# A change to a kernel

A Trainium2 kernel in raw Bass. Each change is traced through the code before it is run; then its result is given, and at the end why.

## The inputs

From the reference program:

~~~python
D_MODEL = 1024
BATCH = 1
SEQ = 256
DEPTH = 2
N_MIXERS = 2
N_CONV_LAYERS = (DEPTH + 1) // 2
N_MLA_LAYERS = DEPTH // 2
N_DENSE_LAYERS = (DEPTH + 1) // 2
N_MOE_LAYERS = DEPTH // 2
CONV_WIDTH = 3
N_HEADS = 8
QK_NOPE_DIM = 128
QK_ROPE_DIM = 64
QK_HEAD_DIM = QK_NOPE_DIM + QK_ROPE_DIM
V_HEAD_DIM = 128
Q_LORA_RANK = 384
KV_LORA_RANK = 256
ROPE_THETA = 10000.0
Q_BLOCK = 128
D_FF_DENSE = 2816
N_EXPERTS = 8
TOP_K = 2
D_FF_EXPERT = 2048
EPS = 1e-6
DEPTH_2 = 1
CHUNK = 64
MEM_LEN = 256
FOX_HEADS = 8
FOX_HEAD_DIM = 64
FOX_WIDTH = FOX_HEADS * FOX_HEAD_DIM
POOL_WIDTH = D_MODEL - FOX_WIDTH
POOL_WINDOWS = (2, 4, 8, 16)
POOL_GROUPS = len(POOL_WINDOWS)
POOL_GROUP_DIM = POOL_WIDTH // POOL_GROUPS
IN_COLS = 3 * FOX_WIDTH + POOL_WIDTH + FOX_HEADS
MEM_HEADS = 4
MEM_HEAD_DIM = 128
MEM_WIDTH = MEM_HEADS * MEM_HEAD_DIM
D_FF = ((-(-8 * D_MODEL // 3) + 255) // 256) * 256
_drawn_inputs = setup_inputs
def setup_inputs(seed=0):
    out = dict(first_inputs(seed))
    for name, value in second_inputs(seed + 1).items():
        if name != "x":
            out[name + "_2"] = value
    return out
def setup_inputs(seed=0):
    import zlib
    import numpy as np
    out = dict(_drawn_inputs(seed))
    spreads = {}
    factors = {'mla_q_a_norm': 8.0,
     'mla_kv_a_norm': 6.504,
     'mla_q_norm': 8.0,
     'mla_k_norm': 7.701,
     'g_q_fox_2': 6.218,
     'g_k_fox_2': 8.0,
     'g_mem_q_2': 8.0,
     'g_mem_kv_2': 8.0,
     'g_q_mem_2': 8.0,
     'g_k_mem_2': 8.0,
     'g_ffn_2': 8.0}
    for name, (base, spread) in spreads.items():
        noise = np.random.default_rng([zlib.crc32(name.encode()), seed]).standard_normal(out[name].shape)
        drawn = base * np.exp(spread * noise) if base else spread * noise
        out[name] = __import__('jax').numpy.asarray(drawn.astype(out[name].dtype))
    for name, factor in factors.items():
        out[name] = (out[name] * factor).astype(out[name].dtype)
    return out
~~~

## The kernel

This version passes the check below. Parts that the changes do not touch are left out, as marked.

~~~python
from contextlib import ExitStack
import concourse.bass as bass
import numpy as np
from concourse import mybir
P = 128
F32 = mybir.dt.float32
F32R = mybir.dt.float32r
I32 = mybir.dt.int32
ALU = mybir.AluOpType
ACT = mybir.ActivationFunctionType
AX = mybir.AxisListType
D = 1024
KD = D // P
T = 2
S = T * P
HALF = 512
EPS = 1e-6
FF = 2816
KF = FF // P
FF_GROUPS = [(i * HALF, min(HALF, FF - i * HALF)) for i in range(-(-FF // HALF))]
CHUNK = 2048
# ... lines 22 to 27 stand in the diff
Q_RANK, KV_RANK = 384, 256
KQ, KKV = Q_RANK // P, KV_RANK // P
DOWN_COLS = Q_RANK + KV_RANK + ROPE
E = 8
FE = 2048
GU_CHUNKS = 2 * KD
QUARTERS = FE // HALF
EXPERT_CHUNKS = GU_CHUNKS + FE // (2 * P)
SLOT_ROWS = E * P
FOX_HEADS, FOX_DIM = 8, 64
FOX = FOX_HEADS * FOX_DIM
# ... lines 39 to 52 left out
C_IDENT, C_MASK, C_BEFORE, C_UPTO, C_ONES, C_IOTA, C_FREQ, C_TIE, C_ASIDE, C_SEL = np.cumsum(
    [0, P, P, P, P, P, P, ROPE // 2, E, 2 * T]).tolist()
C_END = C_SEL + FOX_HEADS * P
def shape_constants():
# ... lines 57 to 72 left out
    for g, w in enumerate(WINDOWS):
# ... lines 74 to 79 left out
GAINS = [
# ... lines 81 to 83 left out
GAIN_AT = {name: sum(n for _, n in GAINS[:i]) for i, (name, _) in enumerate(GAINS)}
N_GAINS = sum(n for _, n in GAINS)
def weight_stream(A):
    def rows(w, k0, kn, c0, n):
        return w[k0 * P:(k0 + kn) * P, c0:c0 + n].rearrange("(k p) n -> p k n", p=P)
# ... lines 89 to 94 stand in the diff
        out = []
        for c0, n in FF_GROUPS:
            out += tall(tag + "_up", gate, KD, gate_at + c0, n) + tall(tag + "_up", up, KD, up_at + c0, n)
        return out + wide(tag + "_down", down, KF)
# ... lines 99 to 105 stand in the diff
        w, n = A["mla_w_down"][0], DOWN_COLS // 2
        first += [("mla_down", rows(w, k0, 4, q * n, n), 4, n) for k0 in (0, 4)]
    for q in range(2):
        first.append(("mla_ukv", rows(A["mla_w_ukv"][0], 0, KKV, q * D, D), KKV, D))
    for q in range(UQ_GROUPS):
        first.append(("mla_uq", rows(A["mla_w_uq"][0], 0, KQ, q * 2 * QK, 2 * QK), KQ, 2 * QK))
    first += wide("mla_out", A["mla_w_o"][0], KD)
    last = []
    for q in range(4):
        last += tall("fox_in", A["w_in_2"][0], KD, q * HALF, HALF)
    for q in range(2):
        last += tall("mem_kv", A["w_mem_kv_2"][0], KD, q * HALF, HALF)
    last += wide("fox_out", A["w_out_2"][0], KD)
    last += tall("mem_q", A["w_mem_q_2"][0], KD, 0, HALF)
# ... lines 120 to 122 left out
    return first, last
def by_half(j):
    return j // 2 % 2, 2 * (j // 4) + j % 2
def expert_chunk(A, e, c, down_by_half):
# ... lines 127 to 130 left out
    if down_by_half:
        half, q = by_half(j)
        v = w[bass.ds(e, 1), 4 * q * P:4 * (q + 1) * P, half * HALF:(half + 1) * HALF]
        return v.rearrange("e (p i) n -> p (e i) n", i=4), 4, HALF
    v = w[bass.ds(e, 1), 2 * j * P:2 * (j + 1) * P, :]
    return v.rearrange("e (p i) n -> p e (i n)", i=2), 1, 2 * D
def build(nc, A, out, upto=None):
    slots_in = nc.dram_tensor("moe_slots_in", (SLOT_ROWS + 2 * S, D), F32, kind="Internal").ap()
    slots_out = nc.dram_tensor("moe_slots_out", (E, P, D), F32, kind="Internal").ap()
    first, last = weight_stream(A)
    start_of = {}
    for chunks in (first, last):
        for i, c in enumerate(chunks):
            start_of.setdefault(c[0], i)
    MOE0 = len(first)
    PARTS = ["conv", "ffn1", "mla", "moe", "fox", "mem", "ffn2"]
    parts = PARTS if upto is None else PARTS[:PARTS.index(upto) + 1]
    with ExitStack() as ctx:
        sems = {}
        def sem(name):
            if name not in sems:
                sems[name] = ctx.enter_context(nc.semaphore(name))
            return sems[name]
# ... lines 154 to 161 left out
        xT_hi = sb("xT_hi", [P, KD, S], F32R)
        xT_lo = sb("xT_lo", [P, KD, S], F32R)
        junk = sb("junk", [P, T, D], mybir.dt.bfloat16)
        const = sb("const", [P, C_END])
        gain = sb("gain", [P, N_GAINS])
# ... lines 167 to 181 left out
        cos2 = sb("cos2", [P, T, 2, ROPE // 2])
        sin = sb("sin", [P, T, ROPE // 2])
        nsin = sb("nsin", [P, T, ROPE // 2])
        overflow = sb("overflow", [1, 1], I32)
        ident = const[:, C_IDENT:C_IDENT + P]
# ... lines 187 to 198 left out
        region(gain_rows=[P, P], conv_c=[P, T, HALF], conv_v=[P, T, HALF], conv_b=[P, T, HALF],
               conv_t=[P, S], conv_y=[P, 4, S],
               yT_hi=([P, KD, S], F32R), yT_lo=([P, KD, S], F32R), vT=[P, KD, S + 2],
               angle=[P, 2, T, ROPE // 2], turns=[P, T, ROPE // 2])
        angle, turns = M["angle"], M["turns"]
# ... lines 204 to 238 left out
        bank = [ctx.enter_context(nc.psum_tensor(f"bank{i}", [P, HALF], F32)) for i in range(8)]
        block = ctx.enter_context(nc.Block())
        class Stream:
            def __init__(self, tag, chunks):
                self.chunks = chunks
                self.landed = [sem(f"{tag}_landed{i}") for i in range(RING)]
                self.high, self.low, self.used = sem(tag + "_high"), sem(tag + "_low"), sem(tag + "_used")
            def size(self, i):
                return self.chunks[i][2] * self.chunks[i][3] if i < len(self.chunks) else CHUNK
        W1, W2 = Stream("w1", first), Stream("w2", last)
# ... lines 249 to 258 left out
        def load_expert(c, e, first, view, k, n):
            slot = c % EXPERT_RING
            if first and c < RING:
                nc.sync.wait_ge(W1.low, MOE0 + c - RING + 1)
            elif first and c < EXPERT_RING:
# ... lines 264 to 272 left out
        def split_high(i, e, stream):
# ... lines 274 to 280 left out
            if i >= RING:
                nc.scalar.wait_ge(stream.used, i - RING + 1 + EXPERT_CHUNKS * e)
            nc.scalar.activation(w_hi[:, slot, :n], raw_of(i, stream)[:, :n], ACT.Copy).then_inc(stream.high, 1)
# ... lines 284 to 288 left out
        norm_parts = ["conv", "ffn1", "mla", "moe", "fox", "memkv", "mem", "ffn2"]
        per_norm, ffns = {p: 1 for p in norm_parts}, {"ffn1": 1, "ffn2": 1}
        heads = {"mla": HEADS, "fox": FOX_HEADS, "mem": MEM_HEADS}
        gives = {"xT_turned": (4, per_norm), "xT_high": (4, per_norm), "xT_low": (4, per_norm),
                 "squares": (T, per_norm), "root": (1, per_norm), "rinv": (1, per_norm),
                 "silu_done": (len(FF_GROUPS), ffns), "act_done": (len(FF_GROUPS), ffns),
                 "act_turned": (KF // 2, ffns), "act_high": (KF // 2, ffns), "act_low": (KF // 2, ffns),
                 "x_updated": (4, {p: 1 for p in PARTS}),
# ... lines 297 to 302 stand in the diff
            return times * sum(by[n] for n in names[:names.index(part)])
        class Splitter:
            def __init__(self, split, stream, end):
                self.split, self.stream, self.end, self.done = split, stream, end, 0
            def ahead(self, i):
                while self.done < min(i + AHEAD + 1, self.end):
                    self.split(self.done, 0, self.stream)
                    self.done += 1
        ENDS1 = MOE0 + AHEAD if "moe" in parts else min(MOE0, start_of.get({"conv": "ffn1_up", "ffn1": "mla_down"}.get(parts[-1], ""), MOE0))
        ENDS2 = {"moe": 0, "fox": start_of["mem_q"], "mem": start_of["ffn2_up"]}.get(parts[-1], len(last))
        x_ready = {"conv": (("loaded_x_left", 16), ("loaded_x_right", 16))} | {
            p: (("x_updated", before(p, "x_updated") - 2), ("x_updated", before(p, "x_updated"))) for p in PARTS[1:]}
        mem_ready = (("loaded_mem", 16), ("loaded_mem", 16))
        GAIN_OF = {"conv": "norm_mix0", "ffn1": "norm_ffn0", "mla": "norm_mix1", "moe": "norm_ffn1", "fox": "g_mix_2",
                   "mem": "g_mem_q", "ffn2": "g_ffn_2"}
        def g(name, k=0):
            return gain[:, GAIN_AT[name] + k:GAIN_AT[name] + k + 1]
# ... lines 320 to 325 left out
            if jobs == PUT_JOBS:
                return FIRST_PUT
            return FIRST_OVER - OVER_JOBS * E + OVER_JOBS * e
        def per_feature(c, n):
# ... lines 330 to 343 stand in the diff
                    sp.wait_ge(sem("moe_y"), 1 + e)
                    sp.dma_start(slots_out[bass.ds(e, 1), :, :].rearrange("e p d -> p (e d)"), M["y"][:, :])\
                        .then_inc(sem("moe_rows_stored"), 16)
                def load_rows(e):
                    sp.wait_ge(sem("moe_dispatched"), 16 * 2 * T)
                    sp.wait_ge(sem("moe_job"), GATHER_JOBS + TURNED_JOBS * (e - 1))
                    rows = slots_in[:SLOT_ROWS, :].rearrange("(e p) d -> e p d", p=P)
                    sp.dma_start(M["rows_in"][:, :], rows[bass.ds(e, 1), :, :].rearrange("e p d -> p (e d)"))\
                        .then_inc(sem("moe_rows_loaded"), 16)
                def expert(e, first):
                    for c in range(EXPERT_CHUNKS):
                        load_expert(c, e, first, *expert_chunk(A, e, c, False))
# ... lines 356 to 360 left out
                with sp.Fori(1, E - 1) as e:
# ... lines 362 to 366 left out
                sp.wait_ge(sem("overflow_known"), 1)
                over = sp.value_load(overflow[0:1, 0:1], min_val=0, max_val=1)
                with sp.If(over > 0):
                    with sp.Fori(0, E) as e:
                        for c in range(EXPERT_CHUNKS):
                            load_expert(E * EXPERT_CHUNKS + c, e, False, *expert_chunk(A, e, c, True))
                for i, (_, view, k, n) in enumerate(last[:ENDS2]):
                    if i < RING:
                        last_one = MOE0 + E * EXPERT_CHUNKS - EXPERT_RING + (i - MOE0) % RING
                        sp.wait_ge(W1.low, last_one + 1 + over * (E * EXPERT_CHUNKS))
                    load(i, W2, view, k, n)
            for half in range(2):
                sp.wait_ge(sem("x_updated"), before(parts[-1], "x_updated") + 2 * half + 2)
                cols = slice(half * HALF, (half + 1) * HALF)
                sp.dma_start(out[0, :, cols].rearrange("(t p) d -> p t d", p=P), x[:, :, cols])\
                    .then_inc(sem("stored"), 16)
            sp.wait_ge(sem("stored"), 32)
        @block.gpsimd
# ... lines 385 to 390 stand in the diff
            at = GAIN_AT
            rows = M["gain_rows"]
            def load_rows(name, src, n):
                pool.dma_start(rows[at[name]:at[name] + n, :], src).then_inc(sem("loaded_gains"), 16)
            def rows_of(v):
                return v.rearrange("(k p) -> k p", p=P)
            def load_pair(name, src):
                for half in (0, 1):
                    pool.dma_start(rows[at[name]:at[name] + 1, half * FOX_DIM:(half + 1) * FOX_DIM],
# ... lines 400 to 418 left out
            small(forget_w[:, :, :], A["w_in_2"][0][:, 3 * FOX + HALF:].rearrange("(k p) h -> p k h", p=P), "forget")
# ... lines 420 to 450 left out
                small(M["mem"][:, :, :], A["mem_2"][0].rearrange("(t p) d -> p t d", p=P), "mem")
                pool.wait_ge(W2.high, 4)
                small(M["bands"][:, :, :].rearrange("p g s -> p (g s)"), A["shape_bands"], "pool")
                small(M["w_pool"][:, :, :], A["w_pool_2"][0].rearrange("g c d -> c g d"), "pool")
# ... lines 455 to 460 stand in the diff
            def used(w, i):
                w.ahead(i)
                act.wait_ge(w.stream.used, i + 1)
            tables = 0
            def table(func):
                nonlocal tables
# ... lines 467 to 473 stand in the diff
                        k = 2 * b + j
                        ins = A_(hi[:, k, :], bank[4 + b][:, j * S:(j + 1) * S], ACT.Copy, scale=g(gname, k))
                    ins.then_inc(sem("xT_high"), 1)
# ... lines 477 to 480 left out
            def mean_square(p, src, ss, rt):
# ... lines 482 to 485 left out
                A_(rt[:, :], ss[:, :], ACT.Sqrt, bias=eps[:, :], scale=1.0 / D).then_inc(sem("root"), 1)
            def ffn(p, w):
                first_chunk, hi = start_of[p + "_up"], M[p + "_hi"]
                norm(p, x, x_ready[p], GAIN_OF[p], xT_hi, sumsq, root)
                act.wait_ge(sem("rinv"), before(p, "rinv") + 1)
                turned = 0
                def act_high(group):
                    nonlocal turned
                    for j in range(FF_GROUPS[group][1] // S):
                        act.wait_ge(sem("act_turned"), before(p, "act_turned") + turned + 1)
                        b = 4 + 2 * (group % 2) + j
                        A_(hi[:, 2 * turned:2 * turned + 2, :].rearrange("p k s -> p (k s)"), bank[b][:, :],
                           ACT.Copy).then_inc(sem("act_high"), 1)
                        turned += 1
                i = first_chunk
                for group, (_, n) in enumerate(FF_GROUPS):
                    parts_of = KD // (CHUNK // n) if CHUNK // n < KD else 1
                    used(w, i + parts_of - 1)
                    i += 2 * parts_of
                    if group:
                        act.wait_ge(sem("act_done"), before(p, "act_done") + group)
                    for t in range(T):
                        ins = A_(M[p + "_silu"][:, t, :n], bank[t][:, :n], ACT.Silu, scale=rinv[:, t:t + 1])
                    ins.then_inc(sem("silu_done"), 1)
                    if group:
                        act_high(group - 1)
# ... lines 512 to 514 left out
            def attention(p, n_heads, blocks, scale, turn, value_part, filler=None, turned=0):
                st, p_, pT = M[p + "_st"], M[p + "_p"], M[p + "_pT"]
                width = blocks[-1][1]
                def exps(h):
# ... lines 519 to 521 left out
                    for t, (a, b) in enumerate(blocks):
                        ins = A_(p_[:, h % 2, a:b], bank[SCORE_BANKS[p][h % 2]][:, a:b], ACT.Exp,
                                 bias=st[:, h % 2, 1, t:t + 1], scale=scale(t, h), accum_out=st[:, h % 2, 2, t:t + 1])
                    ins.then_inc(sem("exps_done"), 1)
                def copy_turned(h):
# ... lines 527 to 529 left out
                    A_(pT[:, h % 2, :], bank[7][:, :width], ACT.Copy).then_inc(sem("pT"), 1)
                def value_high(h):
                    act.wait_ge(sem("values_in_psum"), before(p, "values_in_psum") + h + 1)
                    dst, src = value_part(h, xT_hi)
                    A_(dst, src, ACT.Copy).then_inc(sem("value_high"), 1)
# ... lines 535 to 540 left out
                            stage(h)
            act.wait_ge(sem("zeroed"), 2)
            act.wait_ge(sem("gains_turned"), 1)
            A_(gain[:, :KD], bank[0][:, :KD], ACT.Copy).then_inc(sem("gains_ready"), 1)
# ... lines 545 to 562 stand in the diff
            def conv_v_turned(half):
                for j in range(2):
                    act.wait_ge(sem("conv_v_turned"), 2 * half + j + 1)
                    k = 4 * half + 2 * j
                    A_(M["vT"][:, k:k + 2, 2:], bank[4 + j][:, :].rearrange("p (k s) -> p k s", k=2),
                       ACT.Copy).then_inc(sem("conv_vT"), 1)
            def conv_high(half):
                act.wait_ge(sem("conv_y_done"), 4 * half + 4)
# ... lines 571 to 581 stand in the diff
            conv_v_turned(1)
            conv_high(1)
            w1.ahead(start_of["conv_out"] + 3)
            if "ffn1" in parts:
                ffn("ffn1", w1)
            if "mla" in parts:
                dn, q, kv, tmp = M["dn"], M["q"], M["kv"], M["tmp"]
                norm("mla", x, x_ready["mla"], GAIN_OF["mla"], xT_hi, sumsq, root)
                act.wait_ge(sem("rinv"), before("mla", "rinv") + 1)
                i, n = start_of["mla_down"], DOWN_COLS // 2
                def latents_high(b):
                    act.wait_ge(sem("mla_c_turned"), b + 1)
                    for at_, k in enumerate(LATENTS[b]):
                        gk = g("q_a", k) if k < KQ else g("kv_a", k - KQ)
                        ins = A_(M["cT_hi"][:, k, :], bank[4 + b][:, at_ * S:(at_ + 1) * S], ACT.Copy, scale=gk)
                    ins.then_inc(sem("mla_c_high"), 1)
                for j in range(2):
                    used(w1, i + 2 * j + 1)
                    for t in range(T):
                        ins = A_(dn[:, t, j * n:(j + 1) * n], bank[2 * j + t][:, :n], ACT.Copy,
                                 scale=rinv[:, t:t + 1])
                    ins.then_inc(sem("mla_dn"), 1)
                    w1.ahead(i + 3)
# ... lines 605 to 607 left out
                for t in range(T):
                    for j, (a, b) in enumerate(((0, Q_RANK), (Q_RANK, Q_RANK + KV_RANK))):
# ... lines 610 to 612 left out
                A_(M["c_root"][:, 0:2], M["c_ss"][:, 0:2], ACT.Sqrt, bias=eps[:, :], scale=1.0 / Q_RANK)
                A_(M["c_root"][:, 2:4], M["c_ss"][:, 2:4], ACT.Sqrt, bias=eps[:, :], scale=1.0 / KV_RANK)\
# ... lines 615 to 620 left out
                for pair in range(HEADS // 2):
                    w1.ahead(start_of["mla_ukv"] + pair // 2)
                    act.wait_ge(sem("mla_kv_done"), pair + 1)
                    for h in (2 * pair, 2 * pair + 1):
# ... lines 625 to 630 left out
                for t in range(T):
                    ins = A_(M["qk_root"][:, t, HEADS:], M["qk_ss"][:, t, HEADS:], ACT.Sqrt, bias=M["k_bias"][:, t:t + 1],
                             scale=1.0 / QK)
                ins.then_inc(sem("mla_qk_root"), 1)
                w1.ahead(start_of["mla_uq"])
                def turn(h):
# ... lines 637 to 640 left out
                    A_(M["qkT"][:, h % 2, S:], bank[4][:, S:], ACT.Copy, scale=g("k_nope")).then_inc(sem("mla_qkT"), 1)
                in_junk = D // QK
                for pair in range(UQ_GROUPS):
                    act.wait_ge(W1.used, start_of["mla_uq"] + pair + 1)
                    for t in range(T):
                        ins = A_(q[:, t, pair * 2 * QK:(pair + 1) * 2 * QK], bank[2 * (pair % 2) + t][:, :2 * QK], ACT.Copy,
                                 scale=M["c_rinv"][:, t:t + 1])
                    ins.then_inc(sem("mla_q_done"), 1)
                    act.wait_ge(sem("mla_q_done"), pair + 1)
# ... lines 650 to 666 left out
            if "moe" in parts:
                h_, rt, rc = M["h"], M["rt"], M["rc"]
                act.wait_ge(sem("loaded_router"), 16)
                A_(router_hi[:, :, :], router[:, :, :], ACT.Copy).then_inc(sem("router_high"), 1)
                norm("moe", x, x_ready["moe"], GAIN_OF["moe"], xT_hi, sumsq, root)
                A_(M["y"][:, :], const[:, :D], ACT.Copy, scale=0.0).then_inc(sem("moe_y"), 1)
# ... lines 673 to 676 left out
                def job_high(number, b, dst):
                    act.wait_ge(sem("moe_job"), number + 1)
                    A_(dst.rearrange("p k s -> p (k s)"), bank[b][:, :], ACT.Copy).then_inc(sem("moe_job_high"), 1)
# ... lines 680 to 683 left out
                def silu(e, number, quarter):
                    act.wait_ge(W1.used, MOE0 + KD + EXPERT_CHUNKS * e)
                    act.wait_ge(sem("moe_job"), number)
                    A_(M["e_act"][:, quarter, :], bank[quarter][:, :], ACT.Silu).then_inc(sem("moe_silu_done"), 1)
                def expert(e):
# ... lines 689 to 704 left out
                    act.wait_ge(W1.used, MOE0 + EXPERT_CHUNKS + EXPERT_CHUNKS * e)
# ... lines 706 to 709 left out
                def expert_put(e, n, number, job, last):
                    for c in range(EXPERT_CHUNKS):
# ... lines 712 to 718 left out
                        if c == 22:
                            act.wait_ge(W1.used, MOE0 + c + EXPERT_CHUNKS * e)
# ... lines 721 to 724 left out
                            A_(M["y"][:, :HALF], bank[0][:, :], ACT.Copy).then_inc(sem("moe_y"), 1)
                    act.wait_ge(W1.used, MOE0 + EXPERT_CHUNKS + EXPERT_CHUNKS * e)
                    A_(M["y"][:, HALF:], bank[1][:, :], ACT.Copy).then_inc(sem("moe_y"), 1)
                for half in range(2):
                    act.wait_ge(sem("moe_job"), half + 1)
                    for k in range(4 * half, 4 * half + 4):
                        ins = A_(M["gT_hi"][:, k, :], bank[6 + half][:, k % 4 * P:(k % 4 + 1) * P], ACT.Copy,
                                 scale=g("norm_ffn1", k))
# ... lines 733 to 746 left out
            if "fox" in parts:
                act.wait_ge(W1.used, MOE0 + E * EXPERT_CHUNKS + over * (E * EXPERT_CHUNKS))
# ... lines 749 to 752 left out
                A_(forget_hi[:, :, :], forget_w[:, :, :], ACT.Copy).then_inc(sem("forget_high"), 1)
                act.wait_ge(sem("rinv"), before("fox", "rinv") + 1)
                for j in range(2):
                    used(w2, 2 * j + 1)
                    for t in range(T):
                        ins = A_(z[:, t, j * HALF:(j + 1) * HALF], bank[2 * j + t][:, :], ACT.Copy,
                                 scale=rinv[:, t:t + 1])
# ... lines 760 to 774 left out
                for k in range(FOX_HEADS // 2):
# ... lines 776 to 778 left out
                    for half in range(2):
                        rows_ = slice(FOX_DIM * half, FOX_DIM * (half + 1))
                        A_(M["fqT"][rows_, 2 * k + half, :], bank[4 + k % 2][rows_, :S], ACT.Copy,
                           scale=gain[rows_, GAIN_AT["g_q_fox"]:GAIN_AT["g_q_fox"] + 1])
# ... lines 783 to 788 left out
                def beside(h):
# ... lines 790 to 793 left out
                    if h < len(WINDOWS):
# ... lines 795 to 797 left out
                        A_(M["mixed"][:, :], bank[4][:, :S], ACT.Copy).then_inc(sem("pool_mixed_copied"), 1)
                    if h in SPLIT_BESIDE:
                        w2.ahead(start_of["mem_kv"] + SPLIT_BESIDE.index(h))
                    if h == 5:
                        act.wait_ge(W2.used, start_of["mem_kv"] + 2)
# ... lines 803 to 815 left out
                def turned_pairs(dst, gname, signal, name):
                    for k in range(MEM_HEADS // 2):
                        act.wait_ge(sem(signal), k + 1)
                        A_(dst[:, 2 * k:2 * k + 2, :], bank[4 + k][:, :].rearrange("p (h s) -> p h s", h=2), ACT.Copy,
                           scale=g(gname)).then_inc(sem(name), 1)
# ... lines 821 to 846 left out
        def _(dve):
# ... lines 848 to 854 left out
            w1, w2 = Splitter(split_low, W1, ENDS1), Splitter(split_low, W2, ENDS2)
            def used(w, i):
                w.ahead(i)
                dve.wait_ge(w.stream.used, i + 1)
# ... lines 859 to 875 left out
            def residual(p, w, last_chunk, halves_apart=False):
                if not halves_apart:
                    w.ahead(last_chunk)
                for half in range(2):
# ... lines 880 to 883 left out
                    else:
                        dve.wait_ge(w.stream.used, last_chunk + 1)
# ... lines 886 to 889 left out
            def ffn(p, w):
# ... lines 891 to 893 left out
                def act_low(group):
                    nonlocal turned
                    for j in range(FF_GROUPS[group][1] // S):
                        dve.wait_ge(sem("act_high"), before(p, "act_high") + turned + 1)
                        b = 4 + 2 * (group % 2) + j
                        pair = slice(2 * turned, 2 * turned + 2)
# ... lines 900 to 904 left out
                for group, (_, n) in enumerate(FF_GROUPS):
# ... lines 906 to 911 left out
                    dve.wait_ge(sem("silu_done"), before(p, "silu_done") + group + 1)
# ... lines 913 to 919 left out
            def attention(p, n_heads, blocks, opposite, turn, value_part, filler=None, turned=0):
# ... lines 921 to 927 left out
                def probabilities(h):
                    dve.wait_ge(sem("exps_done"), before(p, "exps_done") + h + 1)
                    link(V.reciprocal(st[:, h % 2, 3, :], st[:, h % 2, 2, :]))
                    for t, (a, b) in enumerate(blocks):
# ... lines 932 to 934 left out
                def value_low(h):
                    dve.wait_ge(sem("value_high"), before(p, "value_high") + h + 1)
                    lo_, src = value_part(h, xT_lo)
                    hi_, _ = value_part(h, xT_hi)
# ... lines 939 to 950 left out
            dve.wait_ge(sem("gains_ready"), 1)
            norm("conv", lambda: w1.ahead(1 - AHEAD))
            w1.ahead(0)
            dve.wait_ge(sem("loaded_rope"), 48)
            dve.wait_ge(sem("loaded_const"), 16)
            V.tensor_copy(causal[:, 0, :], ident)
# ... lines 957 to 959 left out
            for t in range(T):
                ins = V.tensor_scalar(angle[:, 0, t, :], freq, pos_f[:, t:t + 1], None, ALU.mult)
            link(ins)
            a0, a1 = angle[:, 0, :, :], angle[:, 1, :, :]
# ... lines 964 to 970 left out
                link(V.scalar_tensor_tensor(a0, turns[:, :, :], -c, a0, ALU.mult, ALU.add))
            link(V.tensor_scalar(a1, a0, float(np.pi / 2), None, ALU.add))
            link(V.tensor_scalar(turns[:, :, :], a1, float(np.pi), -two_pi, ALU.is_gt, ALU.mult))
            link(V.tensor_tensor(a1, a1, turns[:, :, :], ALU.add))
            V.tensor_scalar(angle[:, :, :, :], angle[:, :, :, :], 3.1415925, -3.1415925, ALU.min, ALU.max)\
# ... lines 976 to 982 stand in the diff
                for t in range(T):
                    ins = V.scalar_tensor_tensor(M["conv_v"][:, t, :], bank[2 * ((3 * half + 1) % 2) + t][:, :],
                                                 rinv[:, t:t + 1], M["conv_c"][:, t, :], ALU.mult, ALU.mult)
                ins.then_inc(sem("conv_v_done"), 1)
            def conv_taps(half):
# ... lines 988 to 1000 left out
                    dve.wait_ge(sem("conv_y_done"), k + 1)
                dve.wait_ge(sem("conv_y_high"), half + 1)
                part = slice(4 * half, 4 * half + 4)
# ... lines 1004 to 1013 stand in the diff
                ffn("ffn1", w1)
            if "mla" in parts:
                dn, q, kv, tmp, rp = M["dn"], M["q"], M["kv"], M["tmp"], M["rope"]
                norm("mla")
                w1.ahead(start_of["mla_down"] + 1)
# ... lines 1019 to 1022 left out
                dve.wait_ge(sem("rope_tables"), 2)
                for j in range(2):
                    for t in range(T):
                        V.tensor_tensor(cosT[:, j, t, :], cos2[:, t, :, :].rearrange("p a b -> p (a b)"),
                                        rope_g[:, j, :], ALU.mult)
                        V.tensor_tensor(sinT[:, j, t, :n2], nsin[:, t, :], rope_g[:, j, n2:], ALU.mult)
                        ins = V.tensor_tensor(sinT[:, j, t, n2:], sin[:, t, :], rope_g[:, j, :n2], ALU.mult)
                link(ins)
                w1.ahead(start_of["mla_down"] + 3)
                for b in range(3):
                    dve.wait_ge(sem("mla_c_high"), b + 1)
                    for at_, k in enumerate(LATENTS[b]):
# ... lines 1035 to 1050 left out
                for c in range(2):
                    for s in range(2):
                        if s == 0:
                            w1.ahead(start_of["mla_ukv"] + c)
                            dve.wait_ge(sem("mla_kv_first"), c + 1)
                        else:
                            used(w1, start_of["mla_ukv"] + c)
                        for t in range(T):
                            ins = V.tensor_scalar(kv[:, t, c * D + s * HALF:c * D + (s + 1) * HALF],
# ... lines 1060 to 1062 left out
                def rotate_queries(pair):
                    dve.wait_ge(sem("mla_q_done"), pair + 1)
# ... lines 1065 to 1113 left out
            if "moe" in parts:
# ... lines 1115 to 1182 left out
                def rows_low(n_high, b, half):
                    part = slice(4 * half, 4 * half + 4)
                    job_low(n_high, b, M["gT_lo"][:, part, :], M["gT_hi"][:, part, :])
                def turn_low(n_high, quarter):
                    part = slice(4 * quarter, 4 * quarter + 4)
# ... lines 1188 to 1191 left out
                def expert_act(e, quarter):
# ... lines 1193 to 1195 left out
                    else:
                        dve.wait_ge(W1.used, MOE0 + GU_CHUNKS + EXPERT_CHUNKS * e)
# ... lines 1198 to 1318 left out
            if "fox" in parts:
# ... lines 1320 to 1381 left out
                dve.wait_ge(W2.used, start_of["mem_kv"] + 4)
# ... lines 1383 to 1413 left out
        def _(pe):
# ... lines 1415 to 1423 left out
            def tall(w, i, e, xh, xl, k0, kn, n, banks, start, stop, tokens=T, turned_for=None):
                wh, wl = weights(w, i, e)
                for k in range(kn):
                    if turned_for and k % 2 == 0:
                        pe.wait_ge(sem("xT_low"), before(turned_for, "xT_low") + (k0 + k) // 2 + 1)
                    for t in range(tokens):
                        tok = slice(t * P, (t + 1) * P)
                        ins = three(bank[banks[t]][:, :n], xh[:, k0 + k, tok], xl[:, k0 + k, tok],
                                    wh[:, k * n:(k + 1) * n], wl[:, k * n:(k + 1) * n],
                                    start and k == 0, stop and k == kn - 1)
                ins.then_inc(w.used, 1)
            def wide(w, i, e, xh, xl, k0, banks, start, stop, tokens=T, halves_signal=None):
# ... lines 1436 to 1445 left out
                ins.then_inc(w.used, 1)
            def group(w, i, xh, xl, n, banks, turned_for=None, between=None):
                step = CHUNK // n if CHUNK // n < KD else KD
                for j in range(KD // step):
                    tall(w, i + j, 0, xh, xl, j * step, step, n, banks, j == 0, (j + 1) * step == KD,
                         turned_for=turned_for)
                    if between and j == 0:
                        between()
# ... lines 1454 to 1475 left out
            def out_rest(p, w, chunks, n_heads):
# ... lines 1477 to 1481 left out
                for c in range(chunks):
                    out_half(w, start_of[p + "_out"] + c, 2 * c, 1, c == 0, c == chunks - 1).then_inc(w.used, 1)
# ... lines 1484 to 1492 left out
            def ffn(p, w):
                norm(p, x, x_ready[p])
                i, turned = start_of[p + "_up"], 0
                def turn_group(gr):
# ... lines 1497 to 1499 left out
                    for j in range(n // S):
                        if gr >= 2:
                            pe.wait_ge(sem("act_low"), before(p, "act_low") + 2 * (gr - 2) + j + 1)
                        for k in range(2):
                            for t in range(T):
                                c0 = (2 * j + k) * P
# ... lines 1506 to 1509 left out
                for gr, (_, n) in enumerate(FF_GROUPS):
# ... lines 1511 to 1517 left out
                    group(w, i + parts_of, xT_hi, xT_lo, n, (2, 3))
# ... lines 1519 to 1522 left out
            def attention(p, n_heads, blocks, turn, score, value, filler=None):
                def probabilities(h):
# ... lines 1525 to 1527 left out
                    for at_, (a, b) in enumerate(blocks):
                        ins = turn_(bank[7][:, at_ * P:(at_ + 1) * P], M[p + "_p"][:, h % 2, a:b], ident)
# ... lines 1530 to 1544 left out
            pe.wait_ge(sem("loaded_ident"), 16)
            pe.wait_ge(sem("loaded_first_gain"), 16)
            turn_(bank[0][:, :KD], M["gain_rows"][:KD, :], ident[:KD, :KD]).then_inc(sem("gains_turned"), 1)
            def turn_half(buf, first_bank, name):
                for j in range(2):
                    for k in range(2):
                        for t in range(T):
                            c0 = (2 * j + k) * P
                            ins = turn_(bank[first_bank + j][:, (k * T + t) * P:(k * T + t + 1) * P],
                                        buf[:, t, c0:c0 + P], ident)
                    ins.then_inc(sem(name), 1)
            norm("conv", x, x_ready["conv"])
            pe.wait_ge(sem("gains_ready"), 1)
            bank_free = [None, None, ("conv_c_done", 1), ("conv_v_done", 1), ("conv_b_done", 1), ("conv_c_done", 2)]
            for q_ in range(6):
# ... lines 1560 to 1567 stand in the diff
                if q_ == 2:
                    pe.wait_ge(sem("conv_v_done"), 1)
                    turn_half(M["conv_v"], 4, "conv_v_turned")
                if q_ == 3:
# ... lines 1572 to 1583 left out
            if "mla" in parts:
# ... lines 1585 to 1587 left out
                def turn_latents(b):
                    for at_, k in enumerate(LATENTS[b]):
                        for t in range(T):
                            ins = turn_(bank[4 + b][:, (at_ * T + t) * P:(at_ * T + t + 1) * P],
                                        dn[:, t, k * P:(k + 1) * P], ident)
                    ins.then_inc(sem("mla_c_turned"), 1)
                for j in range(2):
                    for c in range(2):
                        tall(W1, start_of["mla_down"] + 2 * j + c, 0, xT_hi, xT_lo, 4 * c, 4, n, (2 * j, 2 * j + 1),
                             c == 0, c == 1, turned_for="mla")
# ... lines 1598 to 1605 left out
                for c in range(2):
                    wh, wl = weights(W1, start_of["mla_ukv"] + c, 0)
                    for s in range(2):
                        if c:
                            pe.wait_ge(sem("mla_kv_done"), s + 1)
                        for k in range(KKV):
                            cols = slice(k * D + s * HALF, k * D + (s + 1) * HALF)
# ... lines 1613 to 1616 left out
                        ins.then_inc(W1.used if s else sem("mla_kv_first"), 1)
# ... lines 1618 to 1622 left out
                def turn(h):
# ... lines 1624 to 1630 left out
                    if h % 2 == 0:
                        if h:
                            pe.wait_ge(sem("mla_ropeT"), h // 2)
                        for j in range(2):
                            for t in range(T):
                                pair = M["rope"][:, t, j * HEADS + h:j * HEADS + h + 2, :]
# ... lines 1637 to 1662 left out
            if "moe" in parts:
# ... lines 1664 to 1708 left out
                def up(e, together):
                    for k in range(KD - 2):
# ... lines 1711 to 1713 left out
                        ins.then_inc(W1.used, 1)
                    last_two = [(k, weights(W1, MOE0 + KD + k, e)) for k in (KD - 2, KD - 1)]
                    for quarter in range(QUARTERS):
                        for k, (wh, wl) in last_two:
                            ins = product(4 + quarter, k, wh, wl, quarter)
                            if quarter == QUARTERS - 1:
                                ins.then_inc(W1.used, 1)
# ... lines 1721 to 1725 left out
                def expert(e, first):
                    number = first_job(e, TURNED_JOBS)
                    pe.wait_ge(sem("moe_drained"), number - 1 if first else number)
                    for k in range(KD):
# ... lines 1730 to 1736 left out
                        ins.then_inc(W1.used, 1)
# ... lines 1738 to 1753 left out
                def expert_put(e, n, number, job, last):
                    pe.wait_ge(sem("moe_y"), E + 2 * n)
                    for k in range(KD):
# ... lines 1757 to 1759 left out
                        ins.then_inc(W1.used, 1)
# ... lines 1761 to 1807 left out
            if "fox" in parts:
# ... lines 1809 to 1833 left out
                for k in range(FOX_HEADS // 2):
                    if k >= 2:
                        pe.wait_ge(sem("fox_qkT"), k - 1)
                    for j in range(2):
                        for t in range(T):
                            c0 = j * FOX + k * P
# ... lines 1840 to 1854 left out
                def memory_product(quarter):
# ... lines 1856 to 1868 left out
                    if half:
                        ins.then_inc(W2.used, 1)
# ... lines 1871 to 1956 left out
def kernel(**inputs):
# ... lines 1958 to 1961 left out
    A = {n[3:]: nc.dram_tensor(n, a.shape, mybir.dt.from_np(a.dtype), kind="ExternalInput").ap()
# ... lines 1963 to 1966 left out
~~~

## The check

Each version is built for the chip and then run in the instruction-level simulator with its race detector on. The run must end, and the outputs must be finite and agree with the reference within bounds. A version can fail by a data race, a semaphore race, a deadlock, NaN or inf, wrong values, a read of memory that it has not written, or a refusal by the build. The simulator fills memory that was never written with NaN and refuses most reads of bytes that still belong to an earlier tile. The race detector takes semaphore waits and drains, with what follows from them, as order. Queue order serves between TensorE's matmuls and transposes, except in the row-tile case below; on another engine it does not order a compute instruction's write after an earlier compute instruction's read, whatever the distance. It also counts as data races, when nothing orders them, two engines on one PSUM bank and 32-partition quadrant, reads included; two matmuls from different row tiles of one tiling mode into one bank and quadrant; and two Pool instructions in which different Q7 cores both read or both write the same 16 partitions, the cores being counted from each operand's start partition. A wait on an engine's compute instruction covers its earlier compute instructions. Most reads of SBUF or PSUM bytes last written under another tensor's name are refused, padding included.

## Change 1, to the kernel above

~~~diff
--- before.py
+++ after.py
@@ -22,6 +22,7 @@
 RING = 4
 REGION_PAD = 24
 AHEAD = 3
+FIRST_PIECES = ((0, 2), (2, 2), (4, 4))
 EXPERT_RING = RING + 2
 HEADS, NOPE, ROPE = 8, 128, 64
 QK = NOPE + ROPE
@@ -89,6 +90,8 @@
     def tall(name, w, k, c0, n):
         step = min(k, CHUNK // n)
         return [(name, rows(w, k0, step, c0, n), step, n) for k0 in range(0, k, step)]
+    def first_in(name, w, c0, n):
+        return [(name, rows(w, k0, kn, c0, n), kn, n) for k0, kn in FIRST_PIECES]
     def wide(name, w, k):
         return [(name, rows(w, k0, 2, 0, D), 2, D) for k0 in range(0, k, 2)]
     def ffn(tag, gate, gate_at, up, up_at, down):
@@ -99,7 +102,9 @@
     first = []
     for half in range(2):
         for part in (1, 2, 0):
-            first += tall("conv_in", A["conv_w_in"][0], KD, part * D + half * HALF, HALF)
+            take = first_in("conv_in", A["conv_w_in"][0], part * D + half * HALF, HALF) if not first else tall(
+                "conv_in", A["conv_w_in"][0], KD, part * D + half * HALF, HALF)
+            first += take
     first += wide("conv_out", A["conv_w_out"][0], KD)
     first += ffn("ffn1", A["ffn_w_gate"][0], 0, A["ffn_w_up"][0], 0, A["ffn_w_down"][0])
     for q in range(2):
@@ -297,6 +302,8 @@
                  "left_half_summed": (1, {p: int(p != "moe") for p in PARTS})}
         gives |= {n: (1, heads) for n in ("scores_in_psum", "scores_ready", "exps_done", "probs_ready", "pT_turned", "pT",
                                           "values_in_psum", "value_high", "value_low")}
+        def conv_chunk(q):
+            return 2 * q + len(FIRST_PIECES) - 2
         def before(part, signal):
             times, by = gives[signal]
             names = list(by)
@@ -330,14 +337,13 @@
             return c.unsqueeze(len(c.shape)).broadcast_to(list(c.shape) + [n])
         @block.sync
         def _(sp):
-            sp.dma_start(ident, A["shape_const"][:, :P]).then_inc(sem("loaded_ident"), 16)
             for half in range(2):
                 cols = slice(half * HALF, (half + 1) * HALF)
                 sp.dma_start(x[:, :, cols], A["x"][0][:, cols].rearrange("(t p) d -> p t d", p=P))\
                     .then_inc(sem(("loaded_x_left", "loaded_x_right")[half]), 16)
             for i, (_, view, k, n) in enumerate(first[:min(ENDS1, MOE0)]):
                 load(i, W1, view, k, n)
-                if i == 1:
+                if i == 3:
                     sp.dma_start(const[:, P:], A["shape_const"][:, P:]).then_inc(sem("loaded_const"), 16)
             if "moe" in parts:
                 def store_rows(e):
@@ -385,6 +391,7 @@
         def _(pool):
             def small(dst, src, name, scattered=False):
                 pool.dma_start(dst, src, allow_slow_non_contiguous=scattered).then_inc(sem("loaded_" + name), 16)
+            pool.wait_ge(sem("loaded_x_right"), 16)
             small(pos_i[:, :], A["positions"][0].rearrange("(t p) -> p t", p=P), "rope", True)
             small(rope_g[:, 0, :], A["mla_q_norm"][0:1, NOPE:].partition_broadcast(P), "rope")
             small(rope_g[:, 1, :], A["mla_k_norm"][0:1, NOPE:].partition_broadcast(P), "rope")
@@ -455,6 +462,7 @@
         @block.scalar
         def _(act):
             A_ = nc.scalar.activation
+            act.dma_start(ident, A["shape_const"][:, :P]).then_inc(sem("loaded_ident"), 16)
             act.dma_start(M["gain_rows"][:KD, :], A["norm_mix"][0].rearrange("(k p) -> k p", p=P))\
                 .then_inc(sem("loaded_first_gain"), 16)
             w1, w2 = Splitter(split_high, W1, ENDS1), Splitter(split_high, W2, ENDS2)
@@ -467,7 +475,8 @@
                 A_(early[:, tables:tables + 1], eps[:, :], func)
                 tables += 1
             def norm(p, src, ready, gname, hi, ss, rt, between=None):
-                table(ACT.Sqrt)
+                if p != "conv":
+                    table(ACT.Sqrt)
                 for b in range(4):
                     act.wait_ge(sem("xT_turned"), before(p, "xT_turned") + b + 1)
                     for j in range(2):
@@ -545,18 +554,9 @@
             act.wait_ge(sem("gains_ready"), 1)
             norm("conv", x, x_ready["conv"], GAIN_OF["conv"], xT_hi, sumsq, root, lambda: w1.ahead(1 - AHEAD))
             w1.ahead(0)
-            act.wait_ge(sem("gains_turned"), 2)
-            A_(gain[:, KD:], bank[7][:, KD:N_GAINS], ACT.Copy).then_inc(sem("gains_ready"), 1)
-            act.wait_ge(sem("angles"), 1)
-            for j in range(2):
-                A_(cos2[:, :, j, :], angle[:, 1, :, :], ACT.Sin)
-            A_(sin[:, :, :], angle[:, 0, :, :], ACT.Sin).then_inc(sem("rope_tables"), 1)
-            act.wait_ge(sem("rope_tables"), 1)
-            A_(nsin[:, :, :], sin[:, :, :], ACT.Copy, scale=-1.0).then_inc(sem("rope_tables"), 1)
-            act.wait_ge(sem("gains_ready"), 2)
             act.wait_ge(sem("rinv"), before("conv", "rinv") + 1)
             def conv_gate(q, buf, name):
-                used(w1, 2 * q + 1)
+                used(w1, conv_chunk(q) + 1)
                 for t in range(T):
                     ins = A_(buf[:, t, :], bank[2 * (q % 2) + t][:, :], ACT.Copy, scale=rinv[:, t:t + 1])
                 ins.then_inc(sem(name), 1)
@@ -571,11 +571,20 @@
                 A_(M["yT_hi"][:, 4 * half:4 * half + 4, :], M["conv_y"][:, :, :], ACT.Copy)\
                     .then_inc(sem("conv_y_high"), 1)
             conv_gate(0, M["conv_c"], "conv_c_done")
+            act.wait_ge(sem("gains_turned"), 2)
+            A_(gain[:, KD:], bank[7][:, KD:N_GAINS], ACT.Copy).then_inc(sem("gains_ready"), 1)
+            act.wait_ge(sem("angles"), 1)
+            for j in range(2):
+                A_(cos2[:, :, j, :], angle[:, 1, :, :], ACT.Sin)
+            A_(sin[:, :, :], angle[:, 0, :, :], ACT.Sin).then_inc(sem("rope_tables"), 1)
+            act.wait_ge(sem("rope_tables"), 1)
+            A_(nsin[:, :, :], sin[:, :, :], ACT.Copy, scale=-1.0).then_inc(sem("rope_tables"), 1)
+            act.wait_ge(sem("gains_ready"), 2)
             conv_gate(2, M["conv_b"], "conv_b_done")
             conv_v_turned(0)
             act.wait_ge(sem("conv_v_done"), 1)
             conv_gate(3, M["conv_c"], "conv_c_done")
-            w1.ahead(9)
+            w1.ahead(conv_chunk(4) + 1)
             conv_high(0)
             act.wait_ge(sem("conv_b_turned"), 2)
             conv_gate(5, M["conv_b"], "conv_b_done")
@@ -976,7 +985,7 @@
                 .then_inc(sem("angles"), 1)
             dve.wait_ge(sem("gains_ready"), 2)
             def conv_v(half):
-                used(w1, 6 * half + 3)
+                used(w1, conv_chunk(3 * half + 1) + 1)
                 dve.wait_ge(sem("conv_c_done"), half + 1)
                 if half:
                     dve.wait_ge(sem("conv_v_turned"), 2)
@@ -1004,10 +1013,10 @@
                 V.tensor_tensor(M["yT_lo"][:, part, :], M["conv_y"][:, :, :], M["yT_hi"][:, part, :].bitcast(F32),
                                 ALU.subtract).then_inc(sem("conv_y_low"), 1)
             conv_v(0)
-            w1.ahead(8)
+            w1.ahead(conv_chunk(4))
             conv_taps(0)
             conv_v(1)
-            w1.ahead(11)
+            w1.ahead(conv_chunk(5) + 1)
             conv_taps(1)
             residual("conv", w1, start_of["conv_out"] + 3)
             if "ffn1" in parts:
@@ -1560,8 +1569,12 @@
                 if bank_free[q_]:
                     pe.wait_ge(sem(bank_free[q_][0]), bank_free[q_][1])
                 pair = (2 * (q_ % 2), 2 * (q_ % 2) + 1)
-                group(W1, 2 * q_, xT_hi, xT_lo, HALF, pair, "conv" if q_ == 0 else None)
                 if q_ == 0:
+                    for i, (k0, kn) in enumerate(FIRST_PIECES):
+                        tall(W1, i, 0, xT_hi, xT_lo, k0, kn, HALF, pair, k0 == 0, k0 + kn == KD, turned_for="conv")
+                else:
+                    group(W1, conv_chunk(q_), xT_hi, xT_lo, HALF, pair)
+                if q_ == 1:
                     pe.wait_ge(sem("loaded_gains"), 16 * N_GAIN_LOADS)
                     turn_(bank[7][:, :N_GAINS], M["gain_rows"][:N_GAINS, :], ident[:N_GAINS, :N_GAINS])\
                         .then_inc(sem("gains_turned"), 1)
~~~

### Trace

1. Hunks in order.
 - `FIRST_PIECES = ((0, 2), (2, 2), (4, 4))`: three piece shapes.
 - `first_in`: chunks of kn = 2, 2, 4 by 512 columns.
 - `first` list: the first conv_in part uses `first_in`; the other five keep `tall`.
 - `conv_chunk(q)`: returns 2q + 3 - 2 = 2q + 1.
 - sync: the `ident` load leaves this queue; the `const[:, P:]` load moves from after i == 1 to after i == 3.
 - gpsimd: new `pool.wait_ge(sem("loaded_x_right"), 16)` before its small loads.
 - scalar: `ident` is loaded on the Activation queue; `table(ACT.Sqrt)` is skipped for "conv".
 - scalar: the block from `gains_turned` 2 to `gains_ready` 2 (gain, cos2, sin, nsin, bank 7) moves after `conv_gate(0, ...)`; gate indices use `conv_chunk`.
 - vector: indices in `conv_v` and in the `ahead` calls use `conv_chunk`.
 - tensor: q_ = 0 runs three `tall` calls; the transpose of `gain_rows` into bank 7 moves from q_ == 0 to q_ == 1.

2. Chunk numbering. `first` starts with pieces 0, 1, 2 (q = 0), then `tall` with step min(8, 2048 // 512) = 4 gives two chunks each: q = 1 has 3, 4; q = 2 has 5, 6; q = 5 has 11, 12. `conv_chunk(1)` = 3, `conv_chunk(5)` = 11, so `conv_chunk(q) + 1` is the last chunk of q, for q = 0 as well (2). `conv_out` begins at 13, taken from `start_of`. The literals that were replaced agree: 3 became conv_chunk(1)+1 = 4, 9 became conv_chunk(4)+1 = 10, 8 became 9, 11 became 12: each one higher. Numbering is consistent.

3. Do the pieces cover and accumulate rightly? Calls: k0 = 0 with start true; k0 = 2 with neither; k0 = 4, kn = 4 with stop since 4 + 4 == KD. Chunk sizes are 1024, 1024 and 2048 columns, none above CHUNK. `wh[:, k * n:(k + 1) * n]` stays in range. The waits `xT_low` at `(k0 + k) // 2 + 1` come to 1, 2, 3, 4. Each call increments `W1.used` once, so `used` is 3 after q_ = 0, matching `act.wait_ge(w.stream.used, i + 1)` with i = 2. This closes.

4. Does the move of `ident` leave a reader unordered? TensorE has `pe.wait_ge(sem("loaded_ident"), 16)`. The Vector copy `V.tensor_copy(causal[:, 0, :], ident)` waits `loaded_const`, which no longer says anything about the `ident` DMA; the Trainium skill's DMA page gives order only through the completion semaphore. But Vector has first met `dve.wait_ge(sem("gains_ready"), 1)`, which Scalar gives after `gains_turned` 1, which TensorE gives after `loaded_ident`. The chain orders it. The Pool wait on `loaded_x_right` depends only on a sync DMA issued at the start, so it is met.

5. Splits before the first gate on Scalar. `w1.ahead(1 - AHEAD)` is ahead(-2): done < 2, so chunks 0, 1. `w1.ahead(0)`: done < 4, so chunks 2, 3. `used(w1, 2)` calls ahead(2): done < 6, so chunk 4 (waits `used` >= 4 - 4 + 1 = 1) and chunk 5 (waits `used` >= 2). TensorE delivers those from pieces 0 and 1, provided the low halves of 0 and 1 exist. Scalar then waits `used` >= 3.

6. Splits on Vector. `norm("conv", lambda: w1.ahead(1 - AHEAD))` gives low halves of chunks 0, 1; `w1.ahead(0)` gives 2, 3. So `W1.low` reaches 4. Next come the rope angles, ending with `.then_inc(sem("angles"), 1)`, then `dve.wait_ge(sem("gains_ready"), 2)`. Only after that is `conv_v(0)` called, whose `used(w1, conv_chunk(1) + 1)` is ahead(4), the first printed call that splits chunk 4 low. Three lines before the angle loop and seven inside the angle arithmetic are left out; the printed lines around them are the `causal` copy and the range reduction.

7. TensorE, q_ = 0. Pieces 0, 1, 2 need low 1, 2, 3: all present. `used` becomes 3. No transpose is issued here any more, so `gains_turned` stays at 1.

8. TensorE, q_ = 1. `bank_free[1]` is None, so it enters `group(W1, conv_chunk(1), ...)`: chunks 3 and 4 into banks 2, 3. Chunk 3 has its low half. Is chunk 4 ready? `tall` reads `wl` of chunk 4 through `weights(w, i, e)`. The body of `weights` is left out, but wl is written only by the low splitter on Vector, and the product must wait for it, which means `low` = 5. Step 6 shows `low` = 4 until Vector passes `gains_ready` 2.

9. Who gives `gains_ready` 2? Scalar: `A_(gain[:, KD:], bank[7][:, KD:N_GAINS], ACT.Copy).then_inc(sem("gains_ready"), 1)`, after `act.wait_ge(sem("gains_turned"), 2)`. Who gives `gains_turned` 2? TensorE: the `turn_(bank[7]...)` now under `if q_ == 1:`, after the whole group of q_ = 1 in the same instruction stream. So TensorE waits on Vector (low 5), Vector waits on Scalar (gains_ready 2), Scalar waits on TensorE (gains_turned 2). The cycle is closed.

10. Could some other path break it? The old placement needed only chunks 0, 1 before the turn, well inside the four split. Under the old numbering q = 1 would have been chunks 2, 3, also inside the four; the extra piece pushes its second chunk to index 4, just past `ahead(0)`. Scalar's splitter goes to chunk 5, but it writes only high halves and increments `high`. The slot of chunk 4 is free (`used` is at least 1), so the block is purely Vector's position in its stream. No timing changes this.

11. Remaining places. The moved Scalar block reads `angle` after `angles` 1, and Vector can give that without `gains_ready` 2, so that wait is not part of the cycle. Bank 7 held transposed x; piece 2 waits `xT_low` 4 before the later turn, so bank 7 is free by then. Skipping one `table` call shifts the columns of `early` down by one, which stays in range. `const` after i == 3: that sync load comes before any ring wait on chunk 4, so `loaded_const` arrives.

12. Weighing. Indices, accumulation flags and the `ident` move hold. The one fault is the wait cycle of step 9, met on every schedule during the second conv_in group, before any output exists. No race was found on the path up to it. The only reservation is the left-out Vector lines, where a further `ahead` would have to stand to break the cycle; the printed `w1.ahead(0)` just before makes that unlikely. The forecast is a hang: the three engines stop with `low` at 4, `gains_ready` at 1 and `gains_turned` at 1.

Verdict before the run: it deadlocks (chance of passing: 4 in 100).

### Result

The version deadlocked.

~~~text
DeadlockException: Deadlock detected!
simulate(): machine quiescent with 46 timeline(s) still parked — deadlock:
  core 0 I-2370: parked on SemWait { wait: SyncWait { sync_type: semaphore, id: 145, ant_name: Some("gains_ready"), wait_mode: sem_ge_imm, wait_value: Some(2), wait_reg: None }, receive_overhead_ns: 11 }
  core 0 I-4038: parked on SemWait { wait: SyncWait { sync_type: semaphore, id: 105, ant_name: Some("w1_low"), wait_mode: sem_ge_imm, wait_value: Some(5), wait_reg: None }, receive_overhead_ns: 29 }
~~~

## Trying a fix

Step 9 found this cycle: `gains_ready` at 2 is Vector's wait and `w1_low` at 5 TensorE's; Scalar's is not printed. Chunk 4's low half has to precede Vector's wait, which `w1.ahead(1)` supplies while the later transpose stays in place.

~~~diff
--- before.py
+++ after.py
@@ -984,4 +984,5 @@
             V.tensor_scalar(angle[:, :, :, :], angle[:, :, :, :], 3.1415925, -3.1415925, ALU.min, ALU.max)\
                 .then_inc(sem("angles"), 1)
+            w1.ahead(1)
             dve.wait_ge(sem("gains_ready"), 2)
             def conv_v(half):
~~~

`ahead(1)` splits exactly chunk 4. Scalar splits its high half inside `conv_gate(0, ...)`, before waiting for `gains_turned`, and piece 0 supplies `used` 1, so no new cycle forms. TensorE can then finish q_ = 1 and turn the gains. Later splitter calls start from the recorded count and keep their ends. The remaining risk is a race from the moved Scalar block or Activation load that the hang hid, likely small. Chance of passing: 88 in 100.

The patched version passed the check.

The run confirms that the cycle is gone and that the rest of change 1 passes; the patched version was not run on a chip. It cures the fault and gives up no part of the change. "Has to precede Vector's wait" holds only with the turn kept there: passed as `between`, it would need only chunk 3. "`w1_low` at 5 TensorE's" is a guess: `weights` is left out, and sync's load of chunk 8 likely waits for 5 too.

## Why change 1 failed

The rule comes from the code: each engine's program stops at an unmet `wait_ge`, so a ring of such waits never moves. Before the change the turn followed the products of chunks 0 and 1 only, and both had low halves from the four chunks that Vector splits before its wait. A chip would hang too by the code, since the waits are unsatisfiable on any timing.

The trace in hindsight. The cause named is the real one; steps 6, 8 and 9 decided it. Recounted, the chunk numbers (3 and 4 for q_ = 1, `conv_out` at 13) and the split limits (2, 4, 6) hold.

Step 4 is true of the new code in "`loaded_const`, which no longer says anything about the `ident` DMA". Its chain through `gains_ready` 1 stands.

Step 8 rested on the left-out `weights` and step 6 on left-out Vector lines. The parked wait for 5 shows that `low` never passed 4, whichever engine it belongs to. The patched version adds one splitter call and passes, which bears out both steps.

To carry over. When a change adds chunks to a prefetched stream or moves a signalling instruction behind a later group, recount how far each splitter has run before its engine's next wait, and follow that wait back through the instruction that signals it to everything that instruction waits for.
